# A change to a kernel

A Trainium2 kernel in Tile for eight cores. Each change is traced through the code before it is run; then its result is given, and at the end why.

## The inputs

From the reference program:

~~~python
D_MODEL = 1024
BATCH = 1
SEQ = 256
DEPTH = 2
HEAD_DIM = 64
N_HEADS_A = 8
N_KV_A = 2
HPG_A = N_HEADS_A // N_KV_A
N_HEADS_B = 8
N_HEADS = N_HEADS_A + N_HEADS_B
WIDTH_A = N_HEADS_A * HEAD_DIM
WIDTH_B = N_HEADS_B * HEAD_DIM
MIX_WIDTH = WIDTH_A + WIDTH_B
KV_A = N_KV_A * HEAD_DIM
IN_SPLITS = (WIDTH_A, KV_A, KV_A, KV_A, KV_A, KV_A, KV_A, N_HEADS_A * 3, WIDTH_B, WIDTH_B, WIDTH_B)
IN_WIDTH = sum(IN_SPLITS)
CMP_LEN = 32
CMP_STRIDE = 16
CMP_HIDDEN = 256
SEL_BLOCK = 64
SEL_TOPK = 16
WIN_A = 512
NSA_QBLOCK = 64
DIL_PAIRS = ((128, 1), (512, 4), (2048, 16))
N_BUCKETS = 32
MAX_DISTANCE = 2048
D_FF = 2816
N_EXPERTS = 8
TOP_K = 2
D_FF_EXPERT = 3584
MOE_CHUNK = 256
RMS_EPS = 1e-6
NEG = -1e30
SCALE = HEAD_DIM ** -0.5
kernel_name = 'hymba_nsa_dilated_moe_trunk'
_drawn_inputs = setup_float32
def setup_float32(seed: int = 0) -> dict:
    key = jax.random.key(0)
    k = jax.random.split(key, 24)
    n_dense = (DEPTH + 1) // 2
    n_moe = DEPTH // 2
    def nrm(kk, shape, scale):
        return jax.random.normal(kk, shape, jnp.float32) * scale
    def gain(kk, shape):
        return 1.0 + 0.02 * jax.random.normal(kk, shape, jnp.float32)
    return {
        'x': nrm(k[0], (BATCH, SEQ, D_MODEL), 1.0),
        'rel_bias': nrm(k[1], (N_BUCKETS, N_HEADS), 0.5),
        'attn_norm': gain(k[2], (DEPTH, D_MODEL)),
        'w_in': nrm(k[3], (DEPTH, D_MODEL, IN_WIDTH), D_MODEL ** -0.5),
        'nsa_q_norm': gain(k[4], (DEPTH, HEAD_DIM)),
        'nsa_k_norm': gain(k[5], (DEPTH, 3, HEAD_DIM)),
        'cmp_pos': nrm(k[6], (DEPTH, 2, CMP_LEN, HEAD_DIM), 0.1),
        'cmp_w1': nrm(k[7], (DEPTH, 2, CMP_LEN * HEAD_DIM, CMP_HIDDEN), (CMP_LEN * HEAD_DIM) ** -0.5),
        'cmp_b1': nrm(k[8], (DEPTH, 2, CMP_HIDDEN), 0.01),
        'cmp_w2': nrm(k[9], (DEPTH, 2, CMP_HIDDEN, HEAD_DIM), CMP_HIDDEN ** -0.5),
        'dil_q_norm': gain(k[10], (DEPTH, HEAD_DIM)),
        'dil_k_norm': gain(k[11], (DEPTH, HEAD_DIM)),
        'out_norm': gain(k[12], (DEPTH, MIX_WIDTH)),
        'w_out': nrm(k[13], (DEPTH, MIX_WIDTH, D_MODEL), MIX_WIDTH ** -0.5),
        'ffn_norm': gain(k[14], (DEPTH, D_MODEL)),
        'ffn_w_gate': nrm(k[15], (n_dense, D_MODEL, D_FF), D_MODEL ** -0.5),
        'ffn_w_up': nrm(k[16], (n_dense, D_MODEL, D_FF), D_MODEL ** -0.5),
        'ffn_w_down': nrm(k[17], (n_dense, D_FF, D_MODEL), D_FF ** -0.5),
        'router_w': nrm(k[18], (n_moe, D_MODEL, N_EXPERTS), D_MODEL ** -0.5),
        'exp_w_gate': nrm(k[19], (n_moe, N_EXPERTS, D_MODEL, D_FF_EXPERT), D_MODEL ** -0.5),
        'exp_w_up': nrm(k[20], (n_moe, N_EXPERTS, D_MODEL, D_FF_EXPERT), D_MODEL ** -0.5),
        'exp_w_down': nrm(k[21], (n_moe, N_EXPERTS, D_FF_EXPERT, D_MODEL), D_FF_EXPERT ** -0.5),
    }
def setup_float32(seed=0):
    import zlib
    import numpy as np
    out = dict(_drawn_inputs(seed))
    spreads = {}
    factors = {'nsa_k_norm': 3.559, 'cmp_b1': 3.361, 'dil_q_norm': 2.712, 'dil_k_norm': 3.335}
    for name, (base, spread) in spreads.items():
        noise = np.random.default_rng([zlib.crc32(name.encode()), seed]).standard_normal(out[name].shape)
        drawn = base * np.exp(spread * noise) if base else spread * noise
        out[name] = jnp.asarray(drawn.astype(out[name].dtype))
    for name, factor in factors.items():
        out[name] = (out[name] * factor).astype(out[name].dtype)
    return out
def setup_inputs():
    return {k: jnp.asarray(v).astype(jnp.bfloat16) for k, v in setup_float32(0).items()}
~~~

## The kernel

This version passes the check below. Parts that the changes do not touch are left out, as marked.

~~~python
import contextlib
import math
import ml_dtypes
import numpy as np
import concourse.bass as bass
from concourse import mybir
AX = ("core_a", "core_b", "hbm")
GROUPS = [list(range(8))]
L = 2
NS = 96
EPS = 1e-6
NEG = -1e30
SYNC = mybir.DependencyInfo(mybir.DependencyClass.Sync, mybir.DependencyReason.DATA)
C_ID, C_BD, C_TRI, C_IOTA, C_END = 0, 128, 256, 384, 672
OHR = 36
# ... lines 16 to 31 left out
def _consts():
# ... lines 33 to 38 left out
    o = np.zeros((OHR, 514), np.float32)
# ... lines 40 to 57 left out
def kernel(tc, ins, outs):
    nc = tc.nc
    bf, f32, hf = mybir.dt.bfloat16, mybir.dt.float32, mybir.dt.float16
    AF, ALU = mybir.ActivationFunctionType, mybir.AluOpType
    ET = mybir.EngineType
    X = mybir.AxisListType.X
    V, S, T, P = nc.vector, nc.scalar, nc.tensor, nc.gpsimd
    out = outs[0]
    pid = nc.sync.partition_id()
    grp = pid // 4
# ... lines 68 to 75 left out
    dp = es.enter_context(tc.tile_pool(name="dram", bufs=1, space=bass.MemoryType.DRAM))
    def mm(o, l, r, start=True, stop=True, **kw):
        T.matmul(o, l, r, start=start, stop=stop, **kw)
    stream = []
    DEPTH = 4
    def sdma(out_ap, in_ap, eng=None):
        ins_ = (eng or nc.sync).dma_start(out=out_ap, in_=in_ap)
        if len(stream) >= DEPTH:
            tc.add_manual_dep(ins_.ins, stream[-DEPTH].ins.name, SYNC, reason="pace")
        stream.append(ins_)
# ... lines 86 to 91 left out
    cst = cp.tile([128, C_END], bf, name="cst_sb")
    ident = cst[:, C_ID:C_ID + 128]
    bdiag = cst[:, C_BD:C_BD + 128]
# ... lines 95 to 97 left out
    idh = cp.tile([128, 128], hf, name="idh")
    idf = cp.tile([128, 128], f32, name="idf")
    onef = cp.tile([128, 128], f32, name="onef")
    ones = cp.tile([128, 128], bf, name="ones")
    wsrc = cp.tile([128, 512], bf, name="wsrc")
    eps_t = cp.tile([128, 1], f32, name="eps_t")
    zero_t = cp.tile([128, 1], f32, name="zero_t")
    one_t = cp.tile([128, 1], f32, name="one_t")
    h_own = cp.tile([128, 2, 128], f32, name="h_own")
    biasA = cp.tile([128, 2, 256], bf, name="biasA")
    biasB = cp.tile([128, 2, 2, 256], bf, name="biasB")
    maskC = cp.tile([128, 2, 15], f32, name="maskC")
    gt = cp.tile([128, 32], f32, name="gt")
    ga = cp.tile([128, 8], f32, name="ga")
    posT = cp.tile([128, L, 32], f32, name="posT")
    wout = [cp.tile([128, 8, 128], bf, name=f"wout{l}") for l in range(L)]
    rwo = cp.tile([128, 8], bf, name="rwo")
    sel = cp.tile([128, 16], f32, name="sel")
# ... lines 116 to 119 left out
    for j in range(7):
        exp_keys.append(("d", j))
    exp_t = {}
    def load_exp(pool, key):
        kind, j = key
        if kind == "d":
            t = pool.tile([128, 4, 1024], bf, name=f"we_{kind}{j}")
            src = ins["exp_w_down"][0, 0, j * 512:(j + 1) * 512, :].rearrange("(b p) d -> p b d", p=128)
            n = 1
        else:
            t = pool.tile([128, 8, 512], bf, name=f"we_{kind}{j}")
            w = ins["exp_w_gate"] if kind == "g" else ins["exp_w_up"]
            src = w[0, 0, :, j * 512:(j + 1) * 512].rearrange("(k p) f -> p k f", p=128)
            n = 2
        exp_t[key] = t
        for a in range(4):
            sdma(t[:, a * n:(a + 1) * n, :], src[:, a * n:(a + 1) * n, :])
    early = contextlib.ExitStack()
    ep = early.enter_context(tc.sbuf_pool(name="early", bufs=1))
    psp = early.enter_context(tc.psum_pool(name="ps", bufs=7))
    def bank(name, dt=f32):
        return psp.tile([128, 512 if dt == f32 else 1024], dt, name=name, tag="b")
    wps = [None]
    def warm(n):
        if wps[0] is None:
            wps[0] = psp.tile([128, 512], f32, name="wps", tag="w", bufs=1)
        for _ in range(n):
            mm(wps[0][:], ones[:], wsrc[:])
    O_KC, O_VC, O_QA, O_QB, O_KS, O_KB, O_KW, O_VS, O_VW, O_VB, O_G = 0, 64, 128, 192, 256, 320, 384, 448, 512, 576, 640
    def win_tile():
        return ep.tile([128, 8, 643], bf, name="win", tag="win")
    def win_piece(t, l, dst, col, n=64):
        sdma(t[:, :, dst:dst + n], ins["w_in"][l, :, bass.ds(col, n)].rearrange("(k p) c -> p k c", p=128))
# ... lines 153 to 164 stand in the diff
        win_piece(t, l, O_G, 1280 + pid * 3, 3)
    def load_w1(l):
        t = ep.tile([128, 32, 256], bf, name="w1", tag="w1")
        for q in range(4):
            for i in range(2):
                sdma(t[i * 64:(i + 1) * 64, q * 8:(q + 1) * 8, :],
                     ins["cmp_w1"][l, i, q * 512:(q + 1) * 512, :].rearrange("(l d) h -> d l h", d=64))
        t2 = ep.tile([128, 2, 2, 64], bf, name="w2", tag="w2", bufs=2)
        sdma(t2[:], ins["cmp_w2"][l].rearrange("i (h p) d -> p i h d", p=128))
        return t, t2
    def load_wout(l):
        for a in range(2):
            sdma(wout[l][a * 64:(a + 1) * 64, :, :], ins["w_out"][l, a * 512:a * 512 + 512, :].rearrange("(k p) c -> p k c", p=64))
    man = tc.manual_schedule(engines={ET.PE, ET.Activation, ET.DVE, ET.SP})
    man.__enter__()
    S.preload_act_table_set("natural_log_exp_and_others")
    V.memset(eps_t[:], EPS)
    V.memset(zero_t[:], 0.0)
    V.memset(one_t[:], 1.0)
    P.memset(ones[:], 1.0)
    P.memset(wsrc[:], 1.0)
    P.memset(onef[:], 1.0)
    rows = ep.tile([32, 128], bf, name="rows")
    V.memset(rows[:], 0.0)
    xt = ep.tile([128, 2, 1024], bf, name="xt", tag="rec")
    xo = ep.tile([128, 2, 128], bf, name="xo")
    tblc = ep.tile([OHR, 2], bf, name="tblc")
    oh = ep.tile([OHR, 514], bf, name="oh")
    posn = ep.tile([32, L, 2, 64], bf, name="posn")
# ... lines 194 to 208 stand in the diff
    P.dma_start(out=rows[R_QN:R_QN + 2, 0:64], in_=ins["nsa_q_norm"][:, :])
    P.dma_start(out=rows[R_QN:R_QN + 2, 64:128], in_=ins["dil_q_norm"][:, :])
    P.dma_start(out=rows[R_NK:R_NK + 6, 0:64], in_=ins["nsa_k_norm"].rearrange("l j d -> j l d"))
    P.dma_start(out=rows[R_NK + 2:R_NK + 4, 64:128], in_=ins["dil_k_norm"][:, :])
    P.dma_start(out=rows[R_B1:R_B1 + 8, :], in_=ins["cmp_b1"].rearrange("l i (h p) -> (l i h) p", p=128))
    P.dma_start(out=rows[R_FN:R_FN + 8, :], in_=ins["ffn_norm"][1].rearrange("(k p) -> k p", p=128))
    nc.sync.dma_start(out=rows[R_OA:R_OA + 2, :], in_=ins["attn_norm"][:, bass.ds(pid * 128, 128)])
# ... lines 216 to 223 stand in the diff
    load_wout(0)
    wgu = ep.tile([128, 2, 8, 352], bf, name="wgu")
    wdn = ep.tile([128, 3, 1024], bf, name="wdn")
    for i, nm in enumerate(("ffn_w_gate", "ffn_w_up")):
        src = ins[nm][0].rearrange("(k p) f -> p k f", p=128)
        for a in range(2):
            sdma(wgu[:, i, a * 4:a * 4 + 4, :], src[:, a * 4:a * 4 + 4, :])
    FB = ((0, 128), (128, 128), (256, 96))
    for b, (o, n) in enumerate(FB):
        sdma(wdn[0:n, b, :], ins["ffn_w_down"][0, o:o + n, :])
    NE0 = 3
    for key in exp_keys[:NE0]:
# ... lines 236 to 247 stand in the diff
    st0 = ep.tile([128, 2], f32, name="st0")
# ... lines 249 to 267 stand in the diff
            T.transpose(pt[:, 32 + l * 32:64 + l * 32], posn[:, l, :, :].rearrange("s i d -> s (i d)"), ident[0:32, 0:32])
# ... lines 269 to 294 stand in the diff
    def rowcast(rc):
        dg = ep.tile([128, 2, 128], f32, name="dg", tag="dg")
        V.tensor_tensor(dg[:], idf[:].unsqueeze(1).to_broadcast([128, 2, 128]),
                        rc[:].unsqueeze(2).to_broadcast([128, 2, 128]), ALU.mult)
        def emit():
            rbp = bank("rbp")
            mm(rbp[:, 0:256], onef[:], dg[:].rearrange("p i t -> p (i t)"))
            return rbp
        return emit
    def sumstats(xg, lo, n, name, pool=None):
        st = (pool or ep).tile([128, n], f32, name=name, tag=name)
        V.tensor_reduce(st[:], xg[:, :, lo:lo + 2 * n].bitcast(f32).rearrange("p r c -> p c r"), axis=X, op=ALU.add)
        return st
    def attention(l, hT, st, win, w1, w2):
        t = lambda shape, dt, name, **kw: ep.tile(shape, dt, name=name, tag="at_" + name, **kw)
        rc = t([128, 2], f32, "rc")
        rsqrt(rc[:], st[:], 1.0 / 1024, eps_t[:])
        rowc = rowcast(rc)
        ee = t([128, 2], f32, "ee")
        P.tensor_scalar(ee[:], st[:], 64 * EPS / 1024, 64 * EPS * EPS, ALU.mult, ALU.add)
        eed = t([128, 2, 128], bf, "eed")
        P.tensor_tensor(eed[:], ident.unsqueeze(1).to_broadcast([128, 2, 128]),
                        ee[:].unsqueeze(2).to_broadcast([128, 2, 128]), ALU.mult)
        eed2 = eed[:].rearrange("p i t -> p (i t)")
        def proj(p, rows_, c0, off):
            for k in range(8):
                mm(p[0:rows_, c0:c0 + 256], win[:, k, off:off + rows_], hT[:, k, 0:256], k == 0, k == 7)
        kv = bank("kv")
        proj(kv, 128, 0, O_KC)
        hps = []
        z = t([128, 4, 15], f32, "z")
# ... lines 326 to 332 stand in the diff
        kvs = t([128, 256], f32, "kvs")
# ... lines 334 to 341 stand in the diff
            for s_ in range(32):
                for i in range(2):
                    mm(hps[i][:, h * 16:h * 16 + 15], w1[i * 64:(i + 1) * 64, s_, h * 128:(h + 1) * 128], blk[i * 64:(i + 1) * 64, s_, :], s_ == 0, s_ == 31)
        def hidden_pre():
# ... lines 346 to 354 stand in the diff
            V.tensor_scalar_add(z2[:], z2[:], 1.0)
            V.reciprocal(z2[:], z2[:])
            V.tensor_tensor(hid[:], z[:], z2[:], ALU.mult)
        nat = [None]
        def natural(i):
            if i == 0:
                nat[0] = bank("nat")
            for k in range(8):
                mm(nat[0][:, i * 256:i * 256 + 195], hT[:, k, i * 128:(i + 1) * 128], win[:, k, O_VS:O_VS + 195], k == 0, k == 7)
        kcp = vcp = kcr = None
        kcs = t([64, 15], bf, "kcs")
        kcr = t([64, 15], f32, "kcr")
        kcn = t([64, 15], hf, "kcn")
        vcn = t([15, 64], hf, "vcn")
        def kvc_mm():
            kcp_, vcp_ = bank("kcp"), bank("vcp")
            for h in range(2):
                mm(kcp_[0:64, 0:15], w2[:, 0, h, :], hid[:, h, :], h == 0, h == 1)
            for h in range(2):
                mm(vcp_[0:15, 0:64], hid[:, 2 + h, :], w2[:, 1, h, :], h == 0, h == 1)
            S.activation(kcs[:], kcp_[0:64, 0:15], AF.Square)
            return kcp_, vcp_
        def kvc_norm():
            s4 = bank("s4")
            mm(s4[0:64, 0:15], bdiag[0:64, 0:64], kcs[:])
            rsqrt(kcr[:], s4[0:64, 0:15], 1.0 / 64, eps_t[0:64, :])
# ... lines 381 to 400 stand in the diff
        S.activation(sqw[:], kwp[0:64, 0:256], AF.Square)
# ... lines 402 to 445 stand in the diff
            for i in range(2):
                n = 128 * (i + 1)
                o = s[:, i * 256:i * 256 + n]
                if b < 2:
                    mm(o, ident, biasA[:, i, 0:n], True, False)
                else:
                    mm(o, ident, biasB[:, 0, i, 0:n], True, False)
# ... lines 453 to 491 stand in the diff
            ptp = bank(f"pt{b}", hf)
            T.transpose(ptp[:, 0:128], pr[b][:, 0, 0:128], idh[:])
            T.transpose(ptp[:, 128:256], pr[b][:, 1, 0:128], idh[:])
# ... lines 495 to 545 stand in the diff
        V.tensor_copy(om[:, 256:264].bitcast(f32), so[:, 0:4])
        oG = ep.tile([128, 8, 264], hf, name="oG", tag="oG")
        warm(8)
        exchange(oG[:].bitcast(f32), om[:].bitcast(f32), "repeat", "R p f -> S p R f")
        pA, pB = bank("pA"), bank("pB")
        for i in range(2):
            for k in range(8):
                mm(pA[:, i * 128:(i + 1) * 128], oG[0:64, k, i * 128:(i + 1) * 128], wout[l][0:64, k, :], k == 0, k == 7)
                mm(pB[:, i * 128:(i + 1) * 128], oG[64:128, k, i * 128:(i + 1) * 128], wout[l][64:128, k, :], k == 0, k == 7)
        ro = sumstats(oG, 256, 4, "ro")
        rsqrt(ro[:], ro[:], 1.0 / 512, eps_t[:])
        for u, pp in ((0, pA), (1, pB)):
            for i in range(2):
                V.scalar_tensor_tensor(h_own[:, i, :], pp[:, i * 128:(i + 1) * 128], ro[:, 2 * i + u:2 * i + u + 1], h_own[:, i, :], ALU.mult, ALU.add)
    def send_h(grow):
        hx = ep.tile([128, 260], hf, name="hx", tag="hx")
        jk = ep.tile([128, 128], bf, name="jk", tag="jk")
        pth = bank("pth")
        for i in range(2):
            T.transpose(pth[:, i * 128:(i + 1) * 128], h_own[:, i, :], idf[:])
# ... lines 566 to 572 stand in the diff
    hG = send_h(R_OF)
    stf = sumstats(hG, 256, 2, "stf")
    rsqrt(stf[:], stf[:], 1.0 / 1024, eps_t[:])
    S.preload_act_table_set("silu_and_others")
    rowc = rowcast(stf)
    gu = []
    for b, (o, n) in enumerate(FB):
        p = bank(f"gu{b}")
        for i in range(2):
            for k in range(8):
                mm(p[0:n, i * 256:(i + 1) * 256], wgu[:, i, k, o:o + n], hG[:, k, 0:256], k == 0, k == 7)
        if b == 0:
            rbp = rowc()
            rbf = ep.tile([128, 256], f32, name="rbf", tag="at_rb")
            V.tensor_copy(rbf[:], rbp[:, 0:256])
        gu.append(p)
    fhid = ep.tile([128, 3, 256], hf, name="fhid")
    for b, (o, n) in enumerate(FB):
        a1 = ep.tile([128, 256], f32, name="fa1", tag="fa1", bufs=2)
        V.tensor_tensor(a1[0:n, :], gu[b][0:n, 0:256], rbf[0:n, :], ALU.mult)
        S.activation(a1[0:n, :], a1[0:n, :], AF.Silu)
        V.tensor_tensor(fhid[0:n, b, :], a1[0:n, :], gu[b][0:n, 256:512], ALU.mult)
    S.preload_act_table_set("natural_log_exp_and_others")
    part = ep.tile([128, 8, 2, 128], hf, name="part", tag="sc4")
    dn = {}
    for b, (o, n) in enumerate(FB[:2]):
        for i in range(2):
            for h in range(2):
                if b == 0:
                    dn[i, h] = bank(f"dn{i}{h}")
                mm(dn[i, h][:], fhid[0:n, b, i * 128:(i + 1) * 128], wdn[0:n, b, h * 512:(h + 1) * 512], b == 0, False)
    for i in range(2):
        for h in range(2):
            p = dn[i, h]
            mm(p[:], fhid[0:96, 2, i * 128:(i + 1) * 128], wdn[0:96, 2, h * 512:(h + 1) * 512], False, True)
            dst, src = part[:, h * 4:h * 4 + 4, i, :], p[:].rearrange("p (j d) -> p j d", j=4)
            if h:
                V.tensor_scalar_mul(dst, src, stf[:, i:i + 1])
# ... lines 611 to 617 stand in the diff
        mm(pr_[:, 0:256], idh[:], rec[:, k, :], k == 0, k == 7)
    h2 = h_own[:].rearrange("p i d -> p (i d)")
    V.tensor_tensor(h2, h2, pr_[:, 0:256], ALU.add)
    hG = send_h(R_OA + 1)
    V.tensor_copy(sel[:], selb[:])
    st1 = sumstats(hG, 256, 2, "st1")
    attention(1, hG, st1, win1, *w1_1)
    NX = 256 + 4 + 32
    mx_ = cp.tile([128, NX], hf, name="mxp")
    jk = ep.tile([128, 128], bf, name="jk", tag="jk")
    hTo = ep.tile([128, 256], hf, name="hTo")
    pth = bank("pth")
    for i in range(2):
        T.transpose(pth[:, i * 128:(i + 1) * 128], h_own[:, i, :], idf[:])
        S.activation(jk[:], h_own[:, i, :], AF.Square, accum_out=mx_[:, 256 + 2 * i:258 + 2 * i].bitcast(f32))
    V.tensor_scalar_mul(hTo[:], pth[:, 0:256], gt[:, R_OF + 1:R_OF + 2])
    lgq = bank("lgq")
    for i in range(2):
        mm(lgq[:, i * 8:i * 8 + 8], hTo[:, i * 128:(i + 1) * 128], rwo[:])
    S.copy(mx_[:, 0:256], h2)
    V.tensor_copy(mx_[:, 260:292].bitcast(f32), lgq[:, 0:16])
    early.close()
    late = contextlib.ExitStack()
    lp = late.enter_context(tc.sbuf_pool(name="late", bufs=1, reuse_waits="tile"))
    psp = late.enter_context(tc.psum_pool(name="ps2", bufs=7))
    wps[0] = None
# ... lines 644 to 656 stand in the diff
    eq = lt([128, 2, 8], "eq")
    rank = lt([128, 2], "rank")
    den = lt([128, 2], "den")
# ... lines 660 to 689 stand in the diff
    V.tensor_copy(pos[:], psx[:, 0:2])
    cnt = lt([1, 1], "cnt", mybir.dt.int32)
    V.tensor_copy(cnt[:], psx[0:1, 2:3])
    def dispatch(base):
        Pm = lp.tile([128, 2, NS], hf, name="Pm", tag="Pm")
        for i in range(2):
            V.tensor_scalar(Pm[:, i, :], iota[:, base:base + NS], pos[:, i:i + 1], rm[:, i:i + 1], ALU.is_equal, ALU.mult)
        XT = lp.tile([128, 8, NS], hf, name="XT", tag="XT")
        for q in range(2):
            p = bank("xsel")
            for kk in range(4):
# ... lines 701 to 703 left out
            V.tensor_tensor(XT[:, q * 4:q * 4 + 4, :], p[:, 0:4 * NS].rearrange("p (k s) -> p k s", k=4),
                            gt[:, R_FN + q * 4:R_FN + 4 + q * 4].unsqueeze(2).to_broadcast([128, 4, NS]), ALU.mult)
# ... lines 706 to 708 left out
    def gates_v(base):
        Pg = lp.tile([128, 2, NS], hf, name="Pg", tag="Pm")
        for i in range(2):
            V.tensor_scalar(Pg[:, i, :], iota[:, base:base + NS], pos[:, i:i + 1], gate[:, i:i + 1], ALU.is_equal, ALU.mult)
        return Pg
    def gates_t(Pg):
        pgt = bank("pgt", hf)
        for i in range(2):
            T.transpose(pgt[0:NS, i * 128:(i + 1) * 128], Pg[:, i, :], idh[:])
        PgT = lp.tile([NS, 256], hf, name="PgT", tag="PgT")
        V.tensor_copy(PgT[:], pgt[0:NS, 0:256])
        return PgT
    def experts(XT, mid=None):
        hidm = lp.tile([128, 28, NS], hf, name="hidm", tag="hidm")
        r = None
        for j in range(7):
            for q in range(2):
                p = bank("egu")
# ... lines 727 to 734 left out
                V.tensor_tensor(hidm[:, bb:bb + 2, :], sg[:].rearrange("p (b s) -> p b s", b=2), p[:, 2 * NS:4 * NS].rearrange("p (b s) -> p b s", b=2), ALU.mult)
            if j in (0, 2) and mid is not None:
                r = mid(j, r)
        yT = lp.tile([128, 8, NS], hf, name="yT", tag="yT")
        yp = bank("ytr", hf)
        def back(d):
            T.transpose(yp[0:NS, d * 128:(d + 1) * 128], yT[:, d, :], idh[:])
        for d in range(8):
            p = bank("ydn")
            for b in range(28):
                mm(p[:, 0:NS], exp_t[("d", b // 4)][:, b % 4, d * 128:(d + 1) * 128], hidm[:, b, :], b == 0, b == 27)
            (S.copy if d % 2 else V.tensor_copy)(yT[:, d, :], p[:, 0:NS])
# ... lines 747 to 749 left out
        y = lp.tile([NS, 1024], hf, name="y", tag="y")
        S.copy(y[:, 0:512], yp[0:NS, 0:512])
        V.tensor_copy(y[:, 512:1024], yp[0:NS, 512:1024])
        return y, r
    def scatter(y, PgT, acc):
        for h in range(2):
            for i in range(2):
                p = bank("sct")
                mm(p[:], PgT[:, i * 128:(i + 1) * 128], y[:, h * 512:(h + 1) * 512])
                dst, src = part[:, h * 4:h * 4 + 4, i, :], p[:].rearrange("p (j d) -> p j d", j=4)
                if acc:
                    V.tensor_tensor(dst, dst, src, ALU.add)
                else:
                    (S.copy if i else V.tensor_copy)(dst, src)
    def mid(j, r):
        if j == 2:
            return gates_t(r)
        V.tensor_scalar_add(den[:], den[:], 1.0)
        V.reciprocal(den[:], den[:])
        V.tensor_tensor(gate[:], gate[:], den[:], ALU.mult)
        V.tensor_tensor(gate[:], gate[:], msk[:], ALU.mult)
# ... lines 771 to 776 stand in the diff
    n_own = nc.values_load(cnt[0:1, 0:1], min_val=0, max_val=256)
    def overflow(base):
        XTo = dispatch(base)
        PgTo = gates(base)
        yo, _ = experts(XTo)
        scatter(yo, PgTo, True)
    with tc.If(n_own > NS, preferred_fallthrough_block=False):
        overflow(NS)
# ... lines 785 to 791 stand in the diff
        mm(pr_[:, 0:256], idh[:], rec[:, k, :], k == 0, k == 7)
    ob = lp.tile([128, 256], bf, name="ob")
    V.tensor_tensor(ob[:], h2, pr_[:, 0:256], ALU.add)
    fin = lp.tile([128, 2, 8, 128], bf, name="fin")
    exchange(fin[:], ob[:].rearrange("p (i d) -> p i d", i=2), "repeat", "R p i f -> S p i R f")
    nc.sync.dma_start(out=out[0].rearrange("(i p) d -> p i d", p=128), in_=fin[:].rearrange("p i r d -> p i (r d)"))
    man.__exit__(None, None, None)
    late.close()
    es.close()
~~~

## The check

Each version is built for the chip and then run in the instruction-level simulator with its race detector on. The run must end, and the outputs must be finite and agree with the reference within bounds. A version can fail by a data race, a semaphore race, a deadlock, NaN or inf, wrong values, a read of memory that it has not written, or a refusal by the build. The simulator fills memory that was never written with NaN and refuses most reads of bytes that still belong to an earlier tile. Tile gives a tile its slot at its first write; tiles of one tag take their slots in the order in which the code first writes them, while other ready work may be reordered; a deadlock over slots is found when the kernel is built.

## Change 1, to the kernel above

~~~diff
--- before.py
+++ after.py
@@ -153,12 +153,13 @@
     def win_kv(t, l):
         win_piece(t, l, O_KC, 512 + grp * 64)
         win_piece(t, l, O_VC, 640 + grp * 64)
-    def win_rest(t, l):
+    def win_qk(t, l):
         win_piece(t, l, O_QA, pid * 64)
         win_piece(t, l, O_QB, 1304 + pid * 64)
         win_piece(t, l, O_KS, 768 + grp * 64)
         win_piece(t, l, O_KB, 1816 + pid * 64)
         win_piece(t, l, O_KW, 1024 + grp * 64)
+    def win_v(t, l):
         win_piece(t, l, O_VS, 896 + grp * 64)
         win_piece(t, l, O_VW, 1152 + grp * 64)
         win_piece(t, l, O_VB, 2328 + pid * 64)
@@ -194,15 +195,14 @@
     selb = ep.tile([128, 16], bf, name="selb")
     rowa = ep.tile([8, 128], bf, name="rowa")
     S.dma_start(out=cst[:, 0:128], in_=d_const[:, 0:128])
-    for i in range(2):
-        S.dma_start(out=xt[:, i, :], in_=ins["x"][0, i * 128:(i + 1) * 128, :])
-        if i == 0:
-            S.dma_start(out=rowa[:], in_=ins["attn_norm"][0].rearrange("(k p) -> k p", p=128))
+    S.dma_start(out=xt[:, 0, :], in_=ins["x"][0, 0:128, :])
+    S.dma_start(out=rowa[:], in_=ins["attn_norm"][0].rearrange("(k p) -> k p", p=128))
+    S.dma_start(out=xt[:, 1, :], in_=ins["x"][0, 128:256, :])
     S.dma_start(out=cst[:, 128:C_END], in_=d_const[:, 128:C_END])
     win0 = win_tile()
     R_FN, R_ON, R_OA, R_OF, R_QN, R_NK, R_B1 = 0, 8, 10, 12, 14, 16, 22
+    nc.sync.dma_start(out=tblc[0:32, :], in_=ins["rel_bias"].rearrange("b (t h) -> b t h", t=2)[:, :, bass.ds(pid, 1)].rearrange("b t h -> b (t h)"))
     win_kv(win0, 0)
-    nc.sync.dma_start(out=tblc[0:32, :], in_=ins["rel_bias"].rearrange("b (t h) -> b t h", t=2)[:, :, bass.ds(pid, 1)].rearrange("b t h -> b (t h)"))
     P.dma_start(out=oh[:], in_=d_oh[:, :])
     P.dma_start(out=tblc[32:OHR, :], in_=d_oh[32:OHR, 512:514])
     P.dma_start(out=posn[:], in_=ins["cmp_pos"].rearrange("l i s d -> s l i d"))
@@ -216,8 +216,9 @@
     nc.sync.dma_start(out=rows[R_OF:R_OF + 2, :], in_=ins["ffn_norm"][:, bass.ds(pid * 128, 128)])
     nc.sync.dma_start(out=rows[R_ON:R_ON + 2, 0:64], in_=ins["out_norm"][:, bass.ds(pid * 64, 64)])
     nc.sync.dma_start(out=rows[R_ON:R_ON + 2, 64:128], in_=ins["out_norm"][:, bass.ds(512 + pid * 64, 64)])
+    win_qk(win0, 0)
     w1_0 = load_w1(0)
-    win_rest(win0, 0)
+    win_v(win0, 0)
     nc.sync.dma_start(out=xo[:], in_=ins["x"][0, :, bass.ds(pid * 128, 128)].rearrange("(i p) d -> p i d", p=128))
     nc.sync.dma_start(out=rwo[:], in_=ins["router_w"][0, bass.ds(pid * 128, 128), :])
     nc.sync.dma_start(out=selb[:], in_=d_sel[:, :][bass.ds(pid, 1), :].to_broadcast([128, 16]))
@@ -236,12 +237,13 @@
         load_exp(expw, key)
     win1 = win_tile()
     win_kv(win1, 1)
-    win_rest(win1, 1)
+    win_qk(win1, 1)
+    win_v(win1, 1)
     w1_1 = load_w1(1)
     load_wout(1)
     for key in exp_keys[NE0:NE]:
         load_exp(expw, key)
-    warm(7)
+    warm(13)
     pt = bank("rowaT", bf)
     T.transpose(pt[:, 0:8], rowa[:], ident[0:8, 0:8])
     V.tensor_copy(ga[:], pt[:, 0:8])
@@ -249,19 +251,39 @@
     junk = ep.tile([128, 1024], bf, name="junk", tag="hG")
     hT0 = ep.tile([128, 8, 256], hf, name="hT0", tag="sc4")
     for i in range(2):
-        p = bank("xT", bf)
-        for k in range(8):
-            T.transpose(p[:, k * 128:(k + 1) * 128], xt[:, i, k * 128:(k + 1) * 128], ident)
+        pa_, pb_ = bank("xTa", bf), bank("xTb", bf)
+        for k in range(5):
+            T.transpose(pa_[:, k * 128:(k + 1) * 128], xt[:, i, k * 128:(k + 1) * 128], ident)
+        for k in range(5, 8):
+            T.transpose(pb_[:, k * 128:(k + 1) * 128], xt[:, i, k * 128:(k + 1) * 128], ident)
+        V.tensor_tensor(hT0[:, 0:5, i * 128:(i + 1) * 128], pa_[:].rearrange("p (k t) -> p k t", k=8)[:, 0:5, :],
+                        ga[:, 0:5].unsqueeze(2).to_broadcast([128, 5, 128]), ALU.mult)
         S.activation(junk[:], xt[:, i, :], AF.Square, accum_out=st0[:, i:i + 1])
-        pv_ = p[:].rearrange("p (k t) -> p k t", k=8)
-        V.tensor_tensor(hT0[:, 0:5, i * 128:(i + 1) * 128], pv_[:, 0:5, :], ga[:, 0:5].unsqueeze(2).to_broadcast([128, 5, 128]), ALU.mult)
         for k in range(5, 8):
-            S.activation(hT0[:, k, i * 128:(i + 1) * 128], pv_[:, k, :], AF.Copy, scale=ga[:, k:k + 1])
+            S.activation(hT0[:, k, i * 128:(i + 1) * 128], pb_[:, k * 128:(k + 1) * 128], AF.Copy, scale=ga[:, k:k + 1])
     V.tensor_copy(idh[:], ident)
     V.tensor_copy(idf[:], ident)
+    tb = ep.tile([OHR, 2, 128], bf, name="tb")
+    V.tensor_copy(tb[:], tblc[:].unsqueeze(2).to_broadcast([OHR, 2, 128]))
+    wab = ep.tile([128, 3, 512], bf, name="wab")
+    pa = bank("pa")
+    mm(pa[:], tb[:, 0, :], oh[:, 0:512])
+    pb = bank("pb")
+    mm(pb[:], tb[:, 1, :], oh[:, 0:512])
+    V.tensor_copy(wab[:, 1, :], pb[:])
+    S.copy(wab[:, 0, :], pa[:])
+    V.tensor_tensor(wab[:, 2, :], pb[:], wab[:, 1, :], ALU.subtract)
+    skd = []
+    for j in (1, 0, 2):
+        d = dp.tile([66048], bf, name=f"skew{j}")
+        nc.gpsimd.dma_start(out=d[0:65536].rearrange("(p k) -> p k", k=512), in_=wab[:, j, :])
+        skd.append(d)
+    for j, d in zip((1, 0, 2), skd):
+        for i in range(2):
+            off = 255 - 128 * i
+            src = d[off:off + 511 * 128].rearrange("(p k) -> p k", k=511)[:, 0:256]
+            nc.gpsimd.dma_start(out=biasA[:, i, :] if j == 0 else biasB[:, j - 1, i, :], in_=src)
     def prologue2():
-        tb = ep.tile([OHR, 2, 128], bf, name="tb")
-        V.tensor_copy(tb[:], tblc[:].unsqueeze(2).to_broadcast([OHR, 2, 128]))
         pt = bank("rowsT", bf)
         T.transpose(pt[:, 0:32], rows[:], ident[0:32, 0:32])
         for l in range(L):
@@ -269,26 +291,6 @@
         V.tensor_copy(gt[:], pt[:, 0:32])
         V.tensor_scalar_mul(gt[:, R_QN:R_QN + 2], gt[:, R_QN:R_QN + 2], 0.125)
         V.tensor_copy(posT[:], pt[:, 32:96].rearrange("p (l s) -> p l s", l=L))
-        wab = ep.tile([128, 3, 512], bf, name="wab")
-        pa = bank("pa")
-        mm(pa[:], tb[:, 0, :], oh[:, 0:512])
-        pb = bank("pb")
-        mm(pb[:], tb[:, 1, :], oh[:, 0:512])
-        S.copy(wab[:, 0, :], pa[:])
-        S.copy(wab[:, 1, :], pb[:])
-        def rest():
-            V.tensor_tensor(wab[:, 2, :], pb[:], wab[:, 1, :], ALU.subtract)
-            skd = []
-            for j in range(3):
-                d = dp.tile([66048], bf, name=f"skew{j}")
-                nc.gpsimd.dma_start(out=d[0:65536].rearrange("(p k) -> p k", k=512), in_=wab[:, j, :])
-                skd.append(d)
-            for j in range(3):
-                for i in range(2):
-                    off = 255 - 128 * i
-                    src = skd[j][off:off + 511 * 128].rearrange("(p k) -> p k", k=511)[:, 0:256]
-                    nc.gpsimd.dma_start(out=biasA[:, i, :] if j == 0 else biasB[:, j - 1, i, :], in_=src)
-        return rest
     def rsqrt(dst, src, scale, bias_t):
         S.activation(dst, src, AF.Ln, bias=bias_t, scale=scale)
         S.activation(dst, dst, AF.Exp, bias=zero_t[0:dst.shape[0], :], scale=-0.5)
@@ -326,7 +328,8 @@
         z2 = t([128, 4, 15], f32, "z2")
         hid = t([128, 4, 15], hf, "hid")
         blk = t([128, 32, 15], hf, "blk")
-        rest = prologue2() if l == 0 else None
+        if l == 0:
+            prologue2()
         rbp = rowc()
         rb = t([128, 256], f32, "rb")
         S.copy(rb[:], rbp[:, 0:256])
@@ -334,8 +337,6 @@
         V.tensor_tensor(kvs[:], kv[:, 0:256], rb[:], ALU.mult)
         src = bass.AP(kvs[:].tensor, kvs[:].offset, [list(kvs[:].ap[0]), [1, 32], [16, 15]])
         V.tensor_tensor(blk[:], src, posT[:, l, :].unsqueeze(2).to_broadcast([128, 32, 15]), ALU.add)
-        if rest is not None:
-            rest()
         def compress_mm(h):
             if h == 0:
                 hps.extend([bank("hpk"), bank("hpv")])
@@ -346,9 +347,9 @@
             for i in range(2):
                 V.tensor_tensor(z[:, 2 * i:2 * i + 2, :], hps[i][:, 0:32].rearrange("p (c n) -> p c n", c=2)[:, :, 0:15],
                                 gt[:, R_B1 + 4 * l + 2 * i:R_B1 + 4 * l + 2 * i + 2].unsqueeze(2).to_broadcast([128, 2, 15]), ALU.add)
-            P.tensor_tensor(z2[:], z[:], z[:], ALU.mult)
-            P.tensor_scalar(z2[:], z2[:], 0.044715, 1.0, ALU.mult, ALU.add)
-            P.tensor_tensor(z2[:], z2[:], z[:], ALU.mult)
+            V.tensor_tensor(z2[:], z[:], z[:], ALU.mult)
+            V.tensor_scalar(z2[:], z2[:], 0.044715, 1.0, ALU.mult, ALU.add)
+            V.tensor_tensor(z2[:], z2[:], z[:], ALU.mult)
         def hidden_exp():
             S.activation(z2[:], z2[:], AF.Exp, scale=-2.0 * math.sqrt(2.0 / math.pi))
         def hidden_post():
@@ -381,20 +382,13 @@
         def kvc_fin():
             V.scalar_tensor_tensor(kcn[:], kcp[0:64, 0:15], gt[0:64, R_NK + l:R_NK + 1 + l], kcr[:], ALU.mult, ALU.mult)
             V.tensor_copy(vcn[:], vcp[0:15, 0:64])
-        if l == 0:
-            warm(8)
-            compress_mm(0)
-            warm(2)
-            compress_mm(1)
-            warm(4)
-            hidden_pre()
-            hidden_exp()
-            hidden_post()
-        qk = bank("qk")
-        sq = t([128, 512], bf, "sqqk")
+        sq = t([128, 2, 256], bf, "sqqk")
+        qk = []
         for b in range(2):
-            proj(qk, 128, b * 256, O_QA + 128 * b)
-            S.activation(sq[:, b * 256:(b + 1) * 256], qk[:, b * 256:(b + 1) * 256], AF.Square)
+            p = bank(f"qk{b}")
+            proj(p, 128, 0, O_QA + 128 * b)
+            S.activation(sq[:, b, :], p[:, 0:256], AF.Square)
+            qk.append(p)
         kwp = bank("kwp")
         proj(kwp, 64, 0, O_KW)
         sqw = t([64, 256], bf, "sqw")
@@ -402,44 +396,48 @@
         s2 = bank("s2")
         for b in range(2):
             mm(s2[:, b * 256:(b + 1) * 256], ones[:], eed2, True, False)
-            mm(s2[:, b * 256:(b + 1) * 256], bdiag, sq[:, b * 256:(b + 1) * 256], False, True)
+            mm(s2[:, b * 256:(b + 1) * 256], bdiag, sq[:, b, :], False, True)
         nrm = t([128, 2, 256], f32, "nrm")
         rsqrt(nrm[:].rearrange("p b t -> p (b t)"), s2[:], 1.0 / 64, zero_t[:])
         if l == 1:
             compress_mm(0)
+            compress_mm(1)
         s3 = bank("s3")
         mm(s3[0:64, 0:256], ones[:, 0:64], eed2, True, False)
         mm(s3[0:64, 0:256], bdiag[0:64, 0:64], sqw[:], False, True)
         nrw = t([64, 256], f32, "nrw")
-        rsqrt(nrw[:], s3[0:64, 0:256], 1.0 / 64, zero_t[0:64, :])
-        natural(0)
+        S.activation(nrw[:], s3[0:64, 0:256], AF.Ln, bias=zero_t[0:64, :], scale=1.0 / 64)
         if l == 1:
-            compress_mm(1)
+            hidden_exp()
+        S.activation(nrw[:], nrw[:], AF.Exp, bias=zero_t[0:64, :], scale=-0.5)
+        if l == 1:
+            natural(0)
+            natural(1)
         else:
-            kcp, vcp = kvc_mm()
-            kvc_norm()
-        natural(1)
-        nat = nat[0]
+            warm(10)
         qn = t([128, 2, 256], hf, "qn")
         kwn = t([64, 256], hf, "kwn")
+        if l == 1:
+            hidden_pre()
         for b in range(2):
             gi = (R_QN, R_NK + 2)[b] + l
-            V.scalar_tensor_tensor(qn[:, b, :], qk[:, b * 256:(b + 1) * 256], gt[:, gi:gi + 1], nrm[:, b, :], ALU.mult, ALU.mult)
+            V.scalar_tensor_tensor(qn[:, b, :], qk[b][:, 0:256], gt[:, gi:gi + 1], nrm[:, b, :], ALU.mult, ALU.mult)
+        if l == 1:
+            hidden_post()
         V.scalar_tensor_tensor(kwn[:], kwp[0:64, 0:256], gt[0:64, R_NK + 4 + l:R_NK + 5 + l], nrw[:], ALU.mult, ALU.mult)
         vn = t([128, 2, 192], hf, "vn")
         gl = t([128, 2, 3], f32, "gl")
-        for i in range(2):
-            S.activation(vn[:, i, :], nat[:, i * 256:i * 256 + 192], AF.Copy, scale=rc[:, i:i + 1])
-        if l == 0:
-            kvc_fin()
-            P.tensor_copy(h_own[:], xo[:])
-        else:
-            hidden_pre()
-        for i in range(2):
-            V.tensor_scalar_mul(gl[:, i, :], nat[:, i * 256 + 192:i * 256 + 195], rc[:, i:i + 1])
-        S.activation(gl[:], gl[:], AF.Exp, scale=-1.0)
+        def values():
+            for i in range(2):
+                V.tensor_scalar_mul(gl[:, i, :], nat[0][:, i * 256 + 192:i * 256 + 195], rc[:, i:i + 1])
+            for i in range(2):
+                S.activation(vn[:, i, :], nat[0][:, i * 256:i * 256 + 192], AF.Copy, scale=rc[:, i:i + 1])
+            S.activation(gl[:], gl[:], AF.Exp, scale=-1.0)
+        def gates_fin():
+            V.tensor_scalar_add(gl[:], gl[:], 1.0)
+            V.reciprocal(gl[:], gl[:])
         sc = {}
-        for b in (2, 0, 1):
+        def scores(b):
             s = bank(f"sc{b}")
             q = qn[0:64, 0, :] if b < 2 else qn[64:128, 0, :]
             kk = (qn[0:64, 1, :], kwn[:], qn[64:128, 1, :])[b]
@@ -453,39 +451,44 @@
                     mm(o, ident, biasB[:, 1, i, 0:n], False, False)
                 mm(o, q[:, i * 128:(i + 1) * 128], kk[:, 0:n], False, True)
             sc[b] = s
-        if l == 0:
-            V.tensor_scalar(maskC[:], biasA[:, :, 31:256:16], -1e29, None, ALU.is_gt)
-        mx = [[t([128, 1], f32, f"mx{b}{i}") for i in range(2)] for b in range(4)]
-        sm = [t([128, 2], f32, f"sm{b}") for b in range(4)]
-        pr = [t([128, 2, 256], hf, f"pr{b}") for b in range(3)] + [t([128, 2, 15], hf, "pr3")]
         def scmm():
             s = bank("scc")
             for i in range(2):
                 o = s[:, i * 16:i * 16 + 15]
                 mm(o, ident, biasA[:, i, 31:256:16], True, False)
                 mm(o, qn[0:64, 0, i * 128:(i + 1) * 128], kcn[:], False, True)
-            return s
+            sc[3] = s
+        mx = [t([128, 2], f32, f"mx{b}") for b in range(4)]
+        sm = [t([128, 2], f32, f"sm{b}") for b in range(4)]
+        pr = [t([128, 2, 256], hf, f"pr{b}") for b in range(3)] + [t([128, 2, 15], hf, "pr3")]
+        def part_of(b, i):
+            n = 128 * (i + 1) if b < 3 else 15
+            w_ = 256 if b < 3 else 16
+            return sc[b][:, i * w_:i * w_ + n], pr[b][:, i, 0:n]
         def smax(b):
             for i in range(2):
-                n = 128 * (i + 1) if b < 3 else 15
-                s = sc[b][:, i * 256:i * 256 + n] if b < 3 else scc[:, i * 16:i * 16 + 15]
-                V.tensor_reduce(mx[b][i][:], s, axis=X, op=ALU.max, negate=True)
-                S.activation(pr[b][:, i, 0:n], s, AF.Exp, bias=mx[b][i][:], scale=1.0, accum_out=sm[b][:, i:i + 1])
+                V.tensor_reduce(mx[b][:, i:i + 1], part_of(b, i)[0], axis=X, op=ALU.max, negate=True)
+        def sexp(b):
+            for i in range(2):
+                s, p_ = part_of(b, i)
+                S.activation(p_, s, AF.Exp, bias=mx[b][:, i:i + 1], scale=1.0, accum_out=sm[b][:, i:i + 1])
         def swt(b):
             V.reciprocal(sm[b][:], sm[b][:])
             if b == 3:
                 V.tensor_tensor(sm[b][:], sm[b][:], gl[:, :, 0], ALU.mult)
             for i in range(2):
-                n = 128 * (i + 1) if b < 3 else 15
-                p_ = pr[b][:, i, 0:n]
+                p_ = part_of(b, i)[1]
                 if b == 2:
                     V.tensor_scalar_mul(p_, p_, sm[b][:, i:i + 1])
                 elif b < 2:
                     V.tensor_scalar(p_, p_, sm[b][:, i:i + 1], gl[:, i, b + 1:b + 2], ALU.mult, ALU.mult)
                 else:
                     V.scalar_tensor_tensor(p_, p_, sm[b][:, i:i + 1], maskC[:, i, :], ALU.mult, ALU.mult)
-        oT = bank("oT")
+        oT = None
         def pv(b, ev):
+            nonlocal oT
+            if oT is None:
+                oT = bank("oT")
             r0 = 64 if b == 2 else 0
             vs = {0: 0, 1: 64, 2: 128}[b]
             o = oT[r0:r0 + 64, :]
@@ -495,51 +498,92 @@
             T.transpose(ptp[:, 256:384], pr[b][:, 1, 128:256], idh[:])
             pts = t([128, 384], hf, f"pts{b}")
             ev(pts[:], ptp[:, 0:384])
-            st_ = b in (2, 0)
-            mm(o[:, 0:256], vn[:, 0, vs:vs + 64], pts[:, 0:256], st_, False)
-            mm(o[:, 128:256], vn[:, 1, vs:vs + 64], pts[:, 256:384], False, b != 0)
-        smax(2)
-        if l == 1:
+            def fin():
+                mm(o[:, 0:256], vn[:, 0, vs:vs + 64], pts[:, 0:256], b in (2, 0), False)
+                mm(o[:, 128:256], vn[:, 1, vs:vs + 64], pts[:, 256:384], False, b == 2)
+            return fin
+        def pv3():
+            ptp = bank("pt3", hf)
+            for i in range(2):
+                T.transpose(ptp[0:15, i * 128:(i + 1) * 128], pr[3][:, i, :], idh[:])
+            pts3 = t([15, 256], hf, "pts3")
+            S.copy(pts3[:], ptp[0:15, 0:256])
+            return lambda: mm(oT[0:64, 0:256], vcn[:], pts3[:], False, True)
+        if l == 0:
+            V.tensor_scalar(maskC[:], biasA[:, :, 31:256:16], -1e29, None, ALU.is_gt)
+            scores(2)
+            smax(2)
+            sexp(2)
+            scores(0)
+            smax(0)
+            sexp(0)
+            scores(1)
+            smax(1)
+            sexp(1)
+            swt(2)
+            warm(6)
+            compress_mm(0)
+            compress_mm(1)
+            warm(6)
+            hidden_pre()
             hidden_exp()
+            hidden_post()
+            P.tensor_copy(h_own[:], xo[:])
+            kcp, vcp = kvc_mm()
+            kvc_norm()
+            kvc_fin()
+            natural(0)
+            natural(1)
+            values()
+            gates_fin()
+            f2 = pv(2, V.tensor_copy)
+            swt(0)
+            scmm()
+            f0 = pv(0, V.tensor_copy)
+            smax(3)
+            sexp(3)
+            swt(1)
+            f2()
+            f0()
+            f1 = pv(1, V.tensor_copy)
+            swt(3)
+            f3 = pv3()
+            f1()
+            f3()
+        else:
+            scores(2)
+            values()
+            smax(2)
+            sexp(2)
+            scores(0)
+            kcp, vcp = kvc_mm()
             smax(0)
-            hidden_post()
-            kcp, vcp = kvc_mm()
+            scores(1)
+            sexp(0)
+            kvc_norm()
             swt(2)
-            kvc_norm()
             smax(1)
             kvc_fin()
-            warm(1)
-            pv(2, V.tensor_copy)
-            V.tensor_scalar_add(gl[:], gl[:], 1.0)
-            V.reciprocal(gl[:], gl[:])
-            scc = scmm()
+            sexp(1)
+            scmm()
+            f2 = pv(2, S.copy)
+            gates_fin()
             swt(0)
             smax(3)
-        else:
-            scc = scmm()
-            smax(0)
-            V.tensor_scalar_add(gl[:], gl[:], 1.0)
-            V.reciprocal(gl[:], gl[:])
-            swt(2)
-            smax(1)
-            warm(2)
-            pv(2, V.tensor_copy)
-            swt(0)
-            smax(3)
-        pv(0, S.copy)
-        swt(3)
-        ptp = bank("pt3", hf)
-        for i in range(2):
-            T.transpose(ptp[0:15, i * 128:(i + 1) * 128], pr[3][:, i, :], idh[:])
-        pts3 = t([15, 256], hf, "pts3")
-        S.copy(pts3[:], ptp[0:15, 0:256])
-        swt(1)
-        mm(oT[0:64, 0:256], vcn[:], pts3[:], False, False)
-        pv(1, V.tensor_copy)
+            sexp(3)
+            f0 = pv(0, V.tensor_copy)
+            f2()
+            swt(1)
+            f0()
+            swt(3)
+            f1 = pv(1, S.copy)
+            f3 = pv3()
+            f1()
+            f3()
         om = t([128, 264], hf, "om")
         osq = t([128, 256], bf, "osq")
         S.activation(osq[:], oT[:, 0:256], AF.Square)
-        V.tensor_scalar_mul(om[:, 0:256], oT[:, 0:256], gt[:, R_ON + l:R_ON + l + 1])
+        S.activation(om[:, 0:256], oT[:, 0:256], AF.Copy, scale=gt[:, R_ON + l:R_ON + l + 1])
         so = bank("so")
         for i in range(2):
             mm(so[:, 2 * i:2 * i + 2], osq[:, i * 128:(i + 1) * 128], bsel)
@@ -566,7 +610,7 @@
             S.activation(jk[:], h_own[:, i, :], AF.Square, accum_out=hx[:, 256 + 2 * i:258 + 2 * i].bitcast(f32))
         V.tensor_scalar_mul(hx[:, 0:256], pth[:, 0:256], gt[:, grow:grow + 1])
         hG = ep.tile([128, 8, 260], hf, name="hG", tag="hG")
-        warm(9)
+        warm(12)
         exchange(hG[:].bitcast(f32), hx[:].bitcast(f32), "repeat", "R p f -> S p R f")
         return hG
     attention(0, hT0, st0, win0, *w1_0)
@@ -611,7 +655,7 @@
             else:
                 S.activation(dst, src, AF.Copy, scale=stf[:, i:i + 1])
     rec = ep.tile([128, 8, 256], hf, name="rec", tag="rec")
-    warm(9)
+    warm(12)
     exchange(rec[:], part[:].rearrange("p s i d -> p s (i d)"), "rearrange", "R p S f -> S p R f")
     pr_ = bank("rsum")
     for k in range(8):
@@ -644,13 +688,12 @@
     for key in exp_keys[NE:]:
         load_exp(lp, key)
     hN = lp.tile([128, 8, NX], hf, name="hN", tag="hN")
-    warm(14)
+    warm(17)
     exchange(hN[:].bitcast(f32), mx_[:].bitcast(f32), "repeat", "R p f -> S p R f")
     lt = lambda shape, name, dt=f32: lp.tile(shape, dt, name=name)
     sl = sumstats(hN, 256, 18, "sl", lp)
     rc = lt([128, 2], "rcm")
     rsqrt(rc[:], sl[:, 0:2], 1.0 / 1024, eps_t[:])
-    lg = lt([128, 2, 8], "lg")
     m8 = lt([128, 2, 8], "m8")
     own = lt([128, 2, 8], "own")
     ow = lt([128, 2], "ow")
@@ -660,30 +703,23 @@
     gate = lt([128, 2], "gate")
     msk = lt([128, 2], "msk")
     mskb = lt([128, 2], "mskb", bf)
-    for i in range(2):
-        V.tensor_scalar_mul(lg[:, i, :], sl[:, 2 + 8 * i:10 + 8 * i], rc[:, i:i + 1])
-    V.tensor_tensor(own[:], lg[:], sel[:, 0:8].unsqueeze(1).to_broadcast([128, 2, 8]), ALU.mult)
+    lg = sl[:, 2:18].rearrange("p (i e) -> p i e", i=2)
+    V.tensor_tensor(own[:], lg, sel[:, 0:8].unsqueeze(1).to_broadcast([128, 2, 8]), ALU.mult)
     V.tensor_reduce(ow[:], own[:], axis=X, op=ALU.add)
     for i in range(2):
         V.scalar_tensor_tensor(eq[:, i, :], lg[:, i, :], ow[:, i:i + 1], sel[:, 8:16], ALU.is_equal, ALU.mult)
+    for i in range(2):
         V.scalar_tensor_tensor(eq[:, i, :], lg[:, i, :], ow[:, i:i + 1], eq[:, i, :], ALU.is_gt, ALU.add)
     V.tensor_reduce(rank[:], eq[:], axis=X, op=ALU.add)
-    V.tensor_scalar(msk[:], rank[:], 2.0, None, ALU.is_lt)
-    V.tensor_copy(mskb[:], msk[:])
+    V.tensor_scalar(mskb[:], rank[:], 2.0, None, ALU.is_lt)
     psx = bank("psx")
     mm(psx[:, 0:1], tri, mskb[:, 0:1], True, True)
     mm(psx[:, 1:2], tri, mskb[:, 1:2], True, False)
     mm(psx[:, 1:2], ones[:], mskb[:, 0:1], False, True)
     mm(psx[:, 2:3], ones[:], mskb[:, 0:1], True, False)
     mm(psx[:, 2:3], ones[:], mskb[:, 1:2], False, True)
-    warm(5)
-    for i in range(2):
-        V.max(m8[:, i, :], lg[:, i, :])
-    V.tensor_tensor(den[:], m8[:, :, 1], m8[:, :, 0], ALU.subtract)
-    V.tensor_tensor(gate[:], ow[:], m8[:, :, 0], ALU.subtract)
-    S.activation(den[:], den[:], AF.Exp)
-    S.activation(gate[:], gate[:], AF.Exp)
-    S.preload_act_table_set("silu_and_others")
+    warm(2)
+    V.tensor_copy(msk[:], mskb[:])
     rm = lt([128, 2], "rm")
     V.tensor_tensor(rm[:], rc[:], msk[:], ALU.mult)
     pos = lt([128, 2], "pos")
@@ -771,6 +807,15 @@
         return gates_v(0)
     part = lp.tile([128, 8, 2, 128], hf, name="partm")
     XT = dispatch(0)
+    for i in range(2):
+        V.max(m8[:, i, :], lg[:, i, :])
+    V.tensor_tensor(den[:], m8[:, :, 1], m8[:, :, 0], ALU.subtract)
+    V.tensor_tensor(gate[:], ow[:], m8[:, :, 0], ALU.subtract)
+    V.tensor_tensor(den[:], den[:], rc[:], ALU.mult)
+    V.tensor_tensor(gate[:], gate[:], rc[:], ALU.mult)
+    S.activation(den[:], den[:], AF.Exp)
+    S.activation(gate[:], gate[:], AF.Exp)
+    S.preload_act_table_set("silu_and_others")
     y, PgT = experts(XT, mid)
     scatter(y, PgT, False)
     warm(3)
@@ -785,7 +830,7 @@
         with tc.If(n_own > 2 * NS, preferred_fallthrough_block=False):
             overflow(2 * NS)
     rec = lp.tile([128, 8, 256], hf, name="recm", tag="hN")
-    warm(6)
+    warm(7)
     exchange(rec[:], part[:].rearrange("p s i d -> p s (i d)"), "rearrange", "R p S f -> S p R f")
     pr_ = bank("rsum")
     for k in range(8):
~~~

### Trace

1. The hunks, in diff order.
 - a) `win_rest` splits into `win_qk` and `win_v`; same columns of `win`.
 - b) The x and `rowa` loads are unrolled, and `tblc` loads before `win_kv`.
 - c) `win_qk(win0, 0)` moves ahead of `load_w1(0)`; layer 1 calls both parts.
 - d) `warm(13)`; the x transposes use two banks, `xTa` and `xTb`.
 - e) `tb`, `wab`, `pa`, `pb`, the skew DRAM tiles and the bias loads move from `prologue2` to the prologue.
 - f) `hidden_pre` runs its three products on `V` instead of `P`.
 - g) `qk` becomes two banks; `compress_mm`, `hidden_exp`, `hidden_pre`, `hidden_post`, `natural` and `kvc_*` are re-ordered per layer.
 - h) `mx` becomes `[128, 2]`; `smax` splits into `smax` and `sexp`; `pv` returns a closure; `oT` is made late.
 - i) `om` is written by ScalarE; the warm counts change.
 - j) The router uses `lg` as a view of `sl`; the gate exponentials move after `dispatch(0)`.

2. Hunks a to c. The union of `win_qk` and `win_v` is O_QA to O_KW plus O_VS, O_VW, O_VB and O_G, with `win_kv` giving O_KC and O_VC. All 643 columns still have a writer, and both halves are called for `win0` and `win1`. `xt[:, 0, :]` and `xt[:, 1, :]` read rows 0:128 and 128:256. Nothing is lost.

3. Hunk d. For i = 0, k = 0..4 fills `pa_` columns 0:640 and k = 5..7 fills `pb_` columns 640:1024. The VectorE read takes `[:, 0:5, :]` of `pa_`, that is 0:640; ScalarE reads `pb_` at 640:768, 768:896 and 896:1024. Every column read is a column written, in its own bank. Splitting the banks also keeps ScalarE and VectorE apart, in line with the Trainium skill's PSUM page on bank collisions.

4. Hunk e. `tb` needs `tblc[0:32]` and `tblc[32:36]`, both loaded earlier. `mm(pb...)` precedes `V.tensor_copy(wab[:, 1, :], pb[:])`, and the subtraction reads `pb` and `wab[:, 1]` after that copy. `skd` is appended in order 1, 0, 2 and zipped with 1, 0, 2, so each `d` meets its own `j`. `pa` is read on ScalarE and `pb` on VectorE, different banks. `biasB[:, 0]` and `biasB[:, 1]` get j = 1 and 2. The largest skew read ends at 255 + 511·128 = 65663, below 66048; what the elements past 65536 hold is a property shared by both orders: column indices reach only 127·511 + 255 + 255 = 65407 at the last used element. Those reads are inside the written part.

5. Hunk g, layer 0. After the three score sets come `compress_mm(0)`, `compress_mm(1)`, `hidden_pre()`, `hidden_exp()`, `hidden_post()`, then `kvc_mm`, `kvc_norm`, `kvc_fin`. `z2` is written in `hidden_pre` by `V.tensor_tensor(z2[:], z[:], z[:], ALU.mult)`, then read by the exponential, then by `V.tensor_scalar_add(z2[:], z2[:], 1.0)`. Producer comes before consumer at each place. `natural(0)` and `natural(1)` precede `values()`, and `gates_fin()` precedes `swt(0)`.

6. Hunk g, layer 1, same list. The calls appear in this order: `compress_mm(0)`, `compress_mm(1)` after the `nrm` rsqrt; then the Ln into `nrw`; then
 `if l == 1: hidden_exp()`;
 then the Exp of `nrw`; then `natural(0)`, `natural(1)`; then, after `qn` and `kwn` are named, `if l == 1: hidden_pre()`; then the `qn` products; then `hidden_post()`.
 Question: who writes `z2` before `hidden_exp` reads it? Its body is `S.activation(z2[:], z2[:], AF.Exp, scale=...)`. `z2 = t([128, 4, 15], f32, "z2")` is made anew on each call of `attention`, tag `at_z2`, with `bufs=1` from the pool. In `attention(1, ...)` the writers of this new tile are that activation itself, the `V` products in `hidden_pre` and the two operations in `hidden_post`. The printed lines before `hidden_exp` contain none of them: between the tile's creation and this point stand `rowc`, `rb`, `kvs`, `blk`, the projections, `s2`, `nrm` and the compress matmuls.

7. Could the dependency tracker repair it? Tile derives edges from the order in which the code is traced, so a later `hidden_pre` write becomes a write after read behind `hidden_exp`, never a producer for it. The region is moreover inside `tc.manual_schedule` with Activation and DVE named. The activation is the tile's first write, so the slot is taken there, and the same instruction reads 60 fp32 values per partition that no instruction has put into this tile. The bytes last held layer 0's `z2` (tag `at_z2`), an earlier tile. The check refuses this read of such bytes; were the slot elsewhere, it could be never-written memory.

8. Were that read let through, what follows? `hidden_pre` overwrites `z2` with z·(0.044715·z² + 1) and `hidden_post` computes z / (1 + that), with no exponential left. Layer 1's compressed keys and values would then be wrong. This is a second consequence of the same swap and comes later than the read.

9. Hunk h. Does the 7-slot PSUM tag `b` lock up before that? In layer 1 at `nat`, the banks still unread are `qk0`, `qk1`, `kwp`, `hpk`, `hpv`, plus `nat`: six, since `s2` and `s3` have been read by their Ln. In layer 0, `sc2`, `sc0`, `sc1` are read by `sexp` before `hpk` and `hpv` are written. `oT` is first written in `f2()`, with at most `pt2`, `scc` and `pt0` near it. Each wait is for a reader earlier in the code.

10. `pv` accumulation in `oT`: order f2 (rows 64:128, start), f0 (rows 0:64, start), f1, f3. By the skill's PSUM page, `first_mm` clears the bank over the quadrants written, and these are separate quadrants, so f0 does not disturb f2. f1 and f3 add on set bits. `mx[b]` columns i = 0, 1 are each written before their exponential.

11. Hunks i and j. `lg` drops the positive row scale, which leaves comparisons within a row unchanged; `den` and `gate` are multiplied by `rc` before the exponentials. `mskb` is written before `msk` and the matmuls. `den` and `gate` are written before `mid` reads them at j = 0. These close.

12. Weighing. The early `hidden_exp()` in layer 1 is certain on every schedule, because it is fixed in traced order; nothing in layer 0 or in the build's slot waits appears to stop the kernel sooner. Expected: the run stops at layer 1's activation over `z2`, as a read of bytes still belonging to an earlier tile or never written, with wrong values only as the fallback.

Verdict before the run: it reads memory that it has not written, or goes out of bounds (chance of passing: 3 in 100).

### Result

The version read memory that it had not written, or went out of bounds.

~~~text
concourse.bass_interp.WorkerFailure: Worker process crashed during simulation: 1 (exit code 1), 2 (exit code 1), 3 (exit code 1), 4 (exit code 1), 5 (exit code 1), 6 (exit code 1), 7 (exit code 1), 8 (exit code 1)
Worker 1 raised RuntimeError: Attempt to read data for sbuf tensor z2_1015 (id: 123) accessed memory that's potentially conflicting with
- z2_387 (line 311, id: 65)
(The other workers' errors are in this exception's `raised`, and on stderr.)
~~~

## Trying a fix

Step 6 found this fault, with step 7. z2_1015 is layer 1's z2, first touched by the Exp in hidden_exp(); z2_387 is layer 0's z2. The repair must trace hidden_pre() first in layer 1; it goes directly before hidden_exp(), after both compress_mm calls.

~~~diff
--- before.py
+++ after.py
@@ -409,4 +409,5 @@
         S.activation(nrw[:], s3[0:64, 0:256], AF.Ln, bias=zero_t[0:64, :], scale=1.0 / 64)
         if l == 1:
+            hidden_pre()
             hidden_exp()
         S.activation(nrw[:], nrw[:], AF.Exp, bias=zero_t[0:64, :], scale=-0.5)
@@ -418,6 +419,4 @@
         qn = t([128, 2, 256], hf, "qn")
         kwn = t([64, 256], hf, "kwn")
-        if l == 1:
-            hidden_pre()
         for b in range(2):
             gi = (R_QN, R_NK + 2)[b] + l
~~~

The V products now fill z2 before the Exp, and hps is complete by then. No printed V operation lies between the two places, so VectorE's order is unchanged; ScalarE waits only on earlier VectorE and TensorE work. hpk and hpv are released no later, so seven banks still suffice. The remaining risk is a second fault hidden in the reordered attention or the router, where the printed producers precede their consumers. Chance of passing: 87 in 100.

The patched version passed the check.

The run confirms the forecast: the producers now come before the Exp, and no second fault appeared in the simulator; the patched version was not run on a chip. The patch cures the fault. The second activation on `nrw` now follows an exponential that waits for the compress matmuls and `hidden_pre()`. Another place for the pair is after that activation. No hunk is proven alone.

## Why change 1 failed

The rule that decides is that a tile must be written in program order before it is read, for most reads, this Exp over `z2` included. It comes from the code and the stated check, and the message confirms it.

Before the change, layer 1 called `hidden_pre()` just after the `vn` copies and `hidden_exp()` only after `smax(2)`, so the polynomial was always in the tile first.

A chip would be harmed too (not run), with the wrong layer 1 compressed keys and values that step 8 works out.

The trace in hindsight. The forecast was right. Step 6 decided it by listing the `z2` writers before `hidden_exp`; step 7 named the previous owner, as the message does. Step 6's count of two `hidden_post` operations that write `z2` holds: they are `V.tensor_scalar_add` and `V.reciprocal`, and the third `hidden_post` line writes `hid`. Recounted, 4 times 15 is 60 values, and 127·511 + 255 + 255 is 65407. Step 1f is wrong to call the three `z2` lines of `hidden_pre` products: two are, and the middle one, `V.tensor_scalar`, multiplies and adds; nothing turns on it. In step 4, 65663 is the end of the slice, while the last element read is 65407. The result settles the doubt in step 7 over which bytes lie in the slot. The failing version was built and reached simulation, so step 9 is right that no slot deadlock stops it. The patched version keeps the code of steps 10 and 11 and passes, so no fault there stops the check.

To carry over. When a change splits a chain of in-place helper calls and spreads them between other work, list for each layer's branch the order of calls that write and read the shared tile, and confirm that the first call writes it without reading it.
